# A change to a kernel

A Trainium2 kernel in Tile. Each change is traced through the code before it is run; then its result is given, and at the end why.

## The inputs

From the reference program:

~~~python
D_MODEL = 1024
BATCH = 1
SEQ = 1024
DEPTH = 1
HG_HEADS = 8
HG_EXPAND = 128
HG_KEY_DIM = HG_HEADS * HG_EXPAND
HG_VAL_DIM = D_MODEL
HG_HEAD_V = HG_VAL_DIM // HG_HEADS
HG_CHUNK = 64
ATT_Q_HEADS = 16
ATT_KV_HEADS = 4
ATT_HEAD_DIM = 64
ATT_GROUP = ATT_Q_HEADS // ATT_KV_HEADS
ATT_WIDTH = ATT_Q_HEADS * ATT_HEAD_DIM
KV_WIDTH = ATT_KV_HEADS * ATT_HEAD_DIM
WINDOW = 128
ATT_BLOCK = WINDOW
EPS = 1e-6
IN_SIZES = [
    HG_KEY_DIM,
    HG_KEY_DIM,
    HG_VAL_DIM,
    HG_VAL_DIM,
    ATT_WIDTH,
    KV_WIDTH,
    KV_WIDTH,
    ATT_WIDTH,
    D_MODEL,
    D_MODEL,
]
D_IN = sum(IN_SIZES)
SPLIT_POINTS = [int(s) for s in np.cumsum(IN_SIZES)[:-1]]
kernel_name = "hybrid_hgrn2_swa_sink_gated_block"
_drawn_inputs = setup_inputs
def setup_inputs(seed: int = 0) -> dict:
    key = jax.random.key(seed)
    ks = jax.random.split(key, 12)
    f32 = jnp.float32
    return {
        "x": jax.random.normal(ks[0], (BATCH, SEQ, D_MODEL), f32),
        "norm_w": 1.0 + 0.02 * jax.random.normal(ks[1], (DEPTH, D_MODEL), f32),
        "w_in": jax.random.normal(ks[2], (DEPTH, D_MODEL, D_IN), f32) * D_MODEL ** -0.5,
        "hgrn_lower_bound": 0.1 * jax.random.normal(ks[3], (DEPTH + 1, HG_KEY_DIM), f32),
        "hgrn_norm_w": 1.0 + 0.02 * jax.random.normal(ks[4], (DEPTH, HG_VAL_DIM), f32),
        "w_branch_hgrn": jax.random.normal(ks[5], (DEPTH, HG_VAL_DIM, D_MODEL), f32) * HG_VAL_DIM ** -0.5,
        "attn_sinks": 0.5 * jax.random.normal(ks[6], (DEPTH, ATT_Q_HEADS), f32),
        "w_branch_attn": jax.random.normal(ks[7], (DEPTH, ATT_WIDTH, D_MODEL), f32) * ATT_WIDTH ** -0.5,
        "w_out": jax.random.normal(ks[8], (DEPTH, D_MODEL, D_MODEL), f32) * D_MODEL ** -0.5,
        "final_norm_w": 1.0 + 0.02 * jax.random.normal(ks[9], (D_MODEL,), f32),
    }
def setup_inputs(seed=0):
    import zlib
    import numpy as np
    out = dict(_drawn_inputs(seed))
    spreads = {}
    factors = {'norm_w': 5.613,
     'hgrn_lower_bound': 8.0,
     'hgrn_norm_w': 28.027,
     'attn_sinks': 64.0,
     'final_norm_w': 8.117}
    for name, (base, spread) in spreads.items():
        noise = np.random.default_rng([zlib.crc32(name.encode()), seed]).standard_normal(out[name].shape)
        drawn = base * np.exp(spread * noise) if base else spread * noise
        out[name] = __import__('jax').numpy.asarray(drawn.astype(out[name].dtype))
    for name, factor in factors.items():
        out[name] = (out[name] * factor).astype(out[name].dtype)
    return out
~~~

## The kernel

This version passes the check below.

~~~python
from contextlib import ExitStack
import numpy as np
import concourse.bacc as _bacc
import concourse.bass as bass
import concourse.bass_isa as bass_isa
import concourse.tile as _tile
from concourse import mybir
from concourse._compat import with_exitstack
from concourse.bass_utils import run_bass_kernel_spmd as _run
from concourse.masks import make_identity
F32 = mybir.dt.float32
F16 = mybir.dt.float16
I32 = mybir.dt.int32
U8 = mybir.dt.uint8
AF = mybir.ActivationFunctionType
ALU = mybir.AluOpType
AX = mybir.AxisListType
PSUM = bass.MemoryType.PSUM
P = 128
T = 1024
D = 1024
KT = D // P
NB = T // P
HALF = 512
EPS = 1e-6
NEG = -3.0e38
HQ, HF, HV, HG = 0, 1024, 2048, 3072
AQ, AK, AV, AG = 4096, 5120, 5376, 5632
MH, MA = 6656, 7680
NH = 8
DH = 64
ZS = 2.0**-19
def phys(n):
    return n // 2 if n % 2 == 0 else 4 + n // 2
ROWS = np.concatenate(
    [np.arange(2 * p * P, (2 * p + 1) * P) for p in range(4)]
    + [np.arange((2 * p + 2) * P - 1, (2 * p + 1) * P - 1, -1) for p in range(4)]
)
def view(ap, off, dims):
    base = ap[:, off : off + 1]
    return bass.AP(tensor=base.tensor, offset=base.offset, ap=[base.ap[0]] + dims)
@with_exitstack
def hybrid_block(ctx: ExitStack, tc: _tile.TileContext, x, norm_w, w_in, hlb, hnw, wbh, sinks, wba, w_out, fnw, out):
    nc = tc.nc
    V, A, G, PE, SP = nc.vector, nc.scalar, nc.gpsimd, nc.tensor, nc.sync
    const = ctx.enter_context(tc.tile_pool(name="const", bufs=1))
    wp = ctx.enter_context(tc.tile_pool(name="wp", bufs=3))
    sl = ctx.enter_context(tc.tile_pool(name="sl", bufs=23))
    tiny = ctx.enter_context(tc.tile_pool(name="tiny", bufs=4))
    pj = ctx.enter_context(tc.tile_pool(name="pj", bufs=3, space=PSUM))
    sm = ctx.enter_context(tc.tile_pool(name="sm", bufs=5, space=PSUM))
    uid = [0]
    def nm(s):
        uid[0] += 1
        return f"{s}{uid[0]}"
    def slot(name, shape=None, dt=F32):
        return sl.tile(shape or [P, 1024], dt, tag="s4", name=nm(name))
    def small(name, w, dt=F32, bufs=4):
        return tiny.tile([P, w], dt, tag=f"{name}_{w}", name=nm(name), bufs=bufs)
    def bank(name, pool=None):
        pool = pool or sm
        return pool.tile([P, HALF], F32, tag="bk", name=nm(name))
    def rsqrt(out_ap, in_ap, w):
        h = small("rq_h", w)
        y = small("rq_y", w)
        t = small("rq_t", w)
        yi = small("rq_i", w, I32)
        V.tensor_scalar(yi[:], in_ap.bitcast(I32), 1, None, ALU.logical_shift_right)
        V.tensor_scalar(y[:].bitcast(I32), yi[:], -1.0, float(0x5F3759DF), ALU.mult, ALU.add)
        V.tensor_scalar(h[:], in_ap, -0.5, None, ALU.mult)
        for it in range(3):
            V.tensor_tensor(t[:], y[:], y[:], ALU.mult)
            V.tensor_tensor(t[:], t[:], h[:], ALU.mult)
            dst = out_ap if it == 2 else y[:]
            V.scalar_tensor_tensor(dst, t[:], 1.5, y[:], ALU.add, ALU.mult)
    def pow2_scale(mx, bits):
        r = small("p2_r", 1)
        u = small("p2_u", 1, I32)
        inv = small("p2_inv", 1, bufs=8)
        s = small("p2_s", 1, bufs=8)
        G.partition_all_reduce(r[:], mx, channels=P, reduce_op=bass_isa.ReduceOp.max)
        V.tensor_scalar(r[:], r[:], 1e-30, None, ALU.max)
        V.tensor_scalar(u[:], r[:].bitcast(I32), 0x7F800000, None, ALU.bitwise_and)
        V.tensor_scalar(inv[:], u[:].bitcast(F32), 2.0 ** (1 - bits), None, ALU.mult)
        V.reciprocal(s[:], inv[:])
        return s, inv
    ident = const.tile([P, P], F32, name="ident")
    make_identity(nc, ident[:])
    ones = const.tile([P, 1], F16, name="ones")
    G.memset(ones[:], 1.0)
    nw = const.tile([P, KT], F32, name="nw")
    SP.dma_start(nw[:], norm_w[0].rearrange("(k p) -> p k", p=P))
    xh = const.tile([P, KT, T], F16, name="xh")
    xl = const.tile([P, KT, T], F16, name="xl")
    class Block:
        def __init__(self, src, cols, act_inv):
            self.src, self.cols, self.act_inv = src, cols, act_inv
        def load(self):
            self.raw = wp.tile([P, KT, 256], F32, tag="raw", name=nm("raw"), bufs=2)
            SP.dma_start(self.raw[:], self.src[:, self.cols : self.cols + 256].rearrange("(k p) c -> p k c", p=P))
        def convert(self):
            mx = small("wmx", 1)
            V.tensor_reduce(mx[:], self.raw[:], axis=AX.XY, op=ALU.max, apply_absolute_value=True)
            s, inv = pow2_scale(mx[:], 14)
            self.hi = wp.tile([P, KT, 256], F16, tag="wh", name=nm("wh"), bufs=4)
            self.lo = wp.tile([P, KT, 256], F16, tag="wl", name=nm("wl"), bufs=4)
            A.activation(self.hi[:], self.raw[:], AF.Copy, scale=s[:])
            V.scalar_tensor_tensor(self.lo[:], self.raw[:], s[:], self.hi[:], ALU.mult, ALU.subtract)
            self.wscale_inv = inv
            self.c = None
        def outscale(self):
            if self.c is None:
                self.c = small("wc", 1, bufs=12)
                V.tensor_tensor(self.c[:], self.wscale_inv[:], self.act_inv()[:], ALU.mult)
            return self.c
    class Background:
        def __init__(self):
            self.gens, self.rate, self.acc, self.turn = [], 0.5, 0.0, 0
        def add(self, g):
            self.gens.append(g)
        def step(self, ns):
            self.acc = self.acc + ns * self.rate if self.gens else 0.0
            while self.acc > 0 and self.gens:
                self.acc -= self.one()
        def one(self):
            i = self.turn % len(self.gens)
            try:
                cost = next(self.gens[i])
                self.turn = i + 1
                return cost
            except StopIteration:
                self.gens.pop(i)
                self.turn = i
                return 0.0
        def drain(self):
            while self.gens:
                self.one()
    bg = Background()
    PASSES = ((0, 0), (0, 1), (1, 0))
    def mm_T(ps, blk, ci, act, t0):
        n = 0
        for wi, ai in PASSES:
            w = (blk.hi, blk.lo)[wi]
            for k in range(KT):
                PE.matmul(
                    ps, w[:, k, ci * P : (ci + 1) * P], act(ai, k, t0, HALF), start=(n == 0), stop=(n == 3 * KT - 1)
                )
                n += 1
            bg.step(1710)
    def mm_tok(ps, blk, act, t0, n0=0, ncol=256):
        n = 0
        for wi, ai in PASSES:
            w = (blk.hi, blk.lo)[wi]
            for k in range(KT):
                PE.matmul(
                    ps, act(ai, k, t0, P), w[:, k, n0 : n0 + ncol], start=(n == 0), stop=(n == 3 * KT - 1)
                )
                n += 1
    def xact(ai, k, t0, n):
        return (xh, xl)[ai][:, k, t0 : t0 + n]
    todo = []
    def unit_block(blk, body):
        todo.append((blk, body))
    xinv = []
    def xinv_get():
        return xinv[0]
    nmx = small("nmx", 1)
    V.tensor_reduce(nmx[:], nw[:], axis=AX.X, op=ALU.max, apply_absolute_value=True)
    sx, sxi = pow2_scale(nmx[:], 10)
    sxi_c = const.tile([P, 1], F32, name="sxi_c")
    V.tensor_copy(sxi_c[:], sxi[:])
    xinv.append(sxi_c)
    nws = const.tile([P, KT], F32, name="nws")
    V.tensor_scalar(nws[:], nw[:], sx[:], None, ALU.mult)
    blocks = []
    heads = [dict() for _ in range(NH)]
    ohT, oaT = [None] * NH, [None] * NH
    tmp_tiles = {}
    def half_tmp(name, dt=F32, bufs=3):
        return tiny.tile([P, HALF], dt, tag=name, name=nm(name), bufs=bufs)
    lbc = const.tile([P, NH], F32, name="lbc")
    oml = const.tile([P, NH], F32, name="oml")
    hn = const.tile([P, NH], F32, name="hn")
    snk = const.tile([P, 16], F32, name="snk")
    amask = const.tile([P, 2, 256], F32, name="amask")
    lmask = {}
    sc_bufs = []
    def setup_small():
        l0 = small("l0", NH)
        l1 = small("l1", NH)
        m = small("lm", NH)
        SP.dma_start(l0[:], hlb[0].rearrange("(h p) -> p h", p=P))
        SP.dma_start(l1[:], hlb[1].rearrange("(h p) -> p h", p=P))
        SP.dma_start(hn[:], hnw[0].rearrange("(h p) -> p h", p=P))
        SP.dma_start(snk[:], sinks.broadcast_to([P, 16]))
        V.tensor_tensor(m[:], l0[:], l1[:], ALU.max)
        V.tensor_tensor(l0[:], l0[:], m[:], ALU.subtract)
        V.tensor_tensor(l1[:], l1[:], m[:], ALU.subtract)
        A.activation(l0[:], l0[:], AF.Exp)
        A.activation(l1[:], l1[:], AF.Exp)
        V.tensor_tensor(m[:], l0[:], l1[:], ALU.add)
        V.reciprocal(m[:], m[:])
        V.tensor_tensor(lbc[:], l0[:], m[:], ALU.mult)
        V.tensor_scalar(oml[:], lbc[:], -1.0, 1.0, ALU.mult, ALU.add)
        for c in (1, 2, 4, 8, 16, 32, 64):
            f = small("mk", P)
            G.memset(f[:], 1.0)
            J = 64 // c
            fv = f[:].rearrange("p (j e i) -> p j e i", j=J, e=2)
            G.affine_select(fv, fv, [[-2 * c, J], [-c, 2], [0, c]], ALU.is_ge, 0.0, base=0, channel_multiplier=1)
            G.affine_select(fv, fv, [[2 * c, J], [c, 2], [0, c]], ALU.is_ge, 0.0, base=c - 1, channel_multiplier=-1)
            mk = const.tile([P, HALF], U8, name=f"lmask{c}")
            V.tensor_copy(
                mk[:].rearrange("p (m t) -> p m t", m=4),
                f[:].rearrange("p (o t) -> p o t", o=1).broadcast_to([P, 4, P]),
            )
            lmask[c] = mk
        G.memset(amask[:], 0.0)
        m0, m1 = amask[:, 0], amask[:, 1]
        G.affine_select(m0[:, 0:P], m0[:, 0:P], [[-1, P]], ALU.is_ge, NEG, base=0, channel_multiplier=1)
        G.affine_select(m0[:, P:256], m0[:, P:256], [[-1, P]], ALU.is_ge, NEG, base=P - 2, channel_multiplier=-1)
        G.affine_select(m1[:, 0:P], m1[:, 0:P], [[1, P]], ALU.is_ge, NEG, base=-P, channel_multiplier=1)
        G.affine_select(m1[:, P:256], m1[:, P:256], [[1, P]], ALU.is_ge, NEG, base=0, channel_multiplier=-1)
        for i in range(2):
            s = slot("sc")
            G.memset(s[:], 0.0)
            sc_bufs.append(s)
    def load_x(i):
        xt = slot("xt")
        SP.dma_start(xt[:], x[0, i * P : (i + 1) * P, :])
        return xt
    def norm_x(xt):
        junk = slot("xj")
        ss = small("xss", 1)
        A.activation(junk[:], xt[:], AF.Square, accum_out=ss[:])
        V.tensor_scalar(ss[:], ss[:], 1.0 / D, EPS, ALU.mult, ALU.add)
        r = small("xr", 1)
        rsqrt(r[:], ss[:], 1)
        V.tensor_scalar(xt[:], xt[:], r[:], None, ALU.mult)
    def transpose_x(tiles, half):
        for k in range(KT):
            ps = bank("xT")
            for j in range(4):
                PE.transpose(ps[:, j * P : (j + 1) * P], tiles[j][:, k * P : (k + 1) * P], ident[:])
            dst = slice(half * HALF, (half + 1) * HALF)
            A.activation(xh[:, k, dst], ps[:], AF.Copy, scale=nws[:, k : k + 1])
            V.scalar_tensor_tensor(xl[:, k, dst], ps[:], nws[:, k : k + 1], xh[:, k, dst], ALU.mult, ALU.subtract)
    def u_hf(h0):
        def body(blk):
            c = blk.outscale()
            for i in range(2):
                h = h0 + i
                f, k = slot("f"), slot("k")
                heads[h].update(f=f, k=k)
            for half in range(2):
                for i in range(2):
                    h = h0 + i
                    sli = slice(half * HALF, (half + 1) * HALF)
                    ps = bank("pf", pj)
                    mm_T(ps[:], blk, i, xact, half * HALF)
                    sg = half_tmp("sg", bufs=5)
                    A.activation(sg[:], ps[:], AF.Sigmoid, scale=c[:])
                    f, k = heads[h]["f"], heads[h]["k"]
                    V.tensor_scalar(f[:, sli], sg[:], oml[:, h : h + 1], lbc[:, h : h + 1], ALU.mult, ALU.add)
                    V.tensor_scalar(k[:, sli], f[:, sli], -1.0, 1.0, ALU.mult, ALU.add)
        return body
    def silu_from(ps, c, dst):
        sg = half_tmp("sg", bufs=5)
        A.activation(sg[:], ps[:], AF.Sigmoid, scale=c[:])
        V.scalar_tensor_tensor(dst, ps[:], c[:], sg[:], ALU.mult, ALU.mult)
    def u_hq(h0):
        def body(blk):
            c = blk.outscale()
            for i in range(2):
                heads[h0 + i]["q"] = slot("q")
            for half in range(2):
                for i in range(2):
                    ps = bank("pq", pj)
                    mm_T(ps[:], blk, i, xact, half * HALF)
                    sg = half_tmp("sg", bufs=5)
                    A.activation(sg[:], ps[:], AF.Sigmoid, scale=c[:])
                    q = heads[h0 + i]["q"][:, half * HALF : (half + 1) * HALF]
                    V.scalar_tensor_tensor(q, ps[:], ZS, sg[:], ALU.mult, ALU.mult)
            kap = const.tile([P, 2], F32, name=f"kap{h0}")
            V.tensor_scalar(kap[:, 0:1], c[:], 1.0 / ZS, None, ALU.mult)
            V.tensor_scalar(kap[:, 1:2], kap[:, 0:1], kap[:, 0:1], 1.0 / P, ALU.mult, ALU.mult)
            heads[h0]["kap"] = heads[h0 + 1]["kap"] = kap
        return body
    def tok_units(blk, dsts):
        c = blk.outscale()
        for tp in range(NB // 2):
            ps = bank("pv", pj)
            psv = ps[:].rearrange("p (t n) -> p t n", t=2)
            for i in range(2):
                mm_tok(psv[:, i], blk, xact, (2 * tp + i) * P)
                bg.step(2780)
            for j in range(2):
                A.activation(dsts[j][:, 2 * tp : 2 * tp + 2, :], psv[:, :, j * P : (j + 1) * P], AF.Copy, scale=c[:])
    def u_hv(h0):
        def body(blk):
            for i in range(2):
                heads[h0 + i]["v"] = slot("v", [P, NB, P])
            tok_units(blk, [heads[h0]["v"], heads[h0 + 1]["v"]])
            for i in range(2):
                bg.add(hgrn(h0 + i))
        return body
    def hgrn(h):
        hd = heads[h]
        q, k, f, v, kap = hd["q"], hd["k"], hd["f"], hd["v"], hd["kap"]
        sc = sc_bufs[h % 2]
        qk = slot("qk")
        G.tensor_tensor(qk[:], q[:], k[:], ALU.mult)
        G.tensor_tensor(q[:], q[:], f[:], ALU.mult)
        qkp = slot("qkp", [P, 2, T], F16)
        A.activation(qkp[:, 0], qk[:], AF.Copy)
        V.tensor_tensor(qkp[:, 1], qk[:], qkp[:, 0], ALU.subtract)
        yield 0
        ptot = slot("pt")
        prod, off = f, 0
        for c in (1, 2, 4, 8, 16, 32, 64):
            n = 256 // c
            km = tiny.tile([P, HALF], F32, tag="km", name=nm("km"), bufs=2)
            kdims = [[HALF + c, 2], [2 * c, n], [1, c]]
            qdims = [[HALF - c, 2], [2 * c, n], [1, c]]
            A.activation(view(km, 0, [[c, 2], [2 * c, n], [1, c]]), view(k, 0, kdims), AF.Copy)
            yield 0
            lv = bank("lv")
            for m in range(4):
                PE.matmul(
                    lv[:, m * P : (m + 1) * P].rearrange("p (j e i) -> p j e i", e=2, i=c),
                    km[:, m * P : (m + 1) * P],
                    view(q, m * P + c, [[2 * c, 64 // c], [HALF - c, 2], [1, c]]),
                    start=True,
                    stop=True,
                )
            pdims = [[c, 2], [2 * c, n], [1, c]]
            V.copy_predicated(view(sc, c, qdims), view(lmask[c], 0, pdims), view(lv, 0, pdims))
            po = off if c > 1 else 0
            nb = HALF // c
            G.tensor_tensor(
                view(q, c, qdims), view(q, c, qdims), view(prod, po, [[nb + 1, 2], [2, n], [0, c]]), ALU.mult
            )
            V.tensor_tensor(
                view(k, 0, kdims), view(k, 0, kdims), view(prod, po + 1, [[nb - 1, 2], [2, n], [0, c]]), ALU.mult
            )
            noff = off + 2 * nb if c > 1 else 0
            G.tensor_tensor(
                ptot[:, noff : noff + nb], view(prod, po, [[2, nb]]), view(prod, po + 1, [[2, nb]]), ALU.mult
            )
            prod, off = ptot, noff
            yield 880
        dp = bank("dp")
        for c in range(NB):
            for e in range(2):
                PE.matmul(dp[:, c : c + 1], qkp[:, e, c * P : (c + 1) * P], ones[:], start=(e == 0), stop=(e == 1))
        diag = small("diag", NB)
        V.tensor_copy(diag[:], dp[:, 0:NB])
        kt = slot("kt", [P, NB, P])
        for b in range(2):
            ps = bank("ktp")
            for j in range(4):
                PE.transpose(ps[:, j * P : (j + 1) * P], k[:, (4 * b + j) * P : (4 * b + j + 1) * P], ident[:])
            A.activation(kt[:, 4 * b : 4 * b + 4, :], ps[:].rearrange("p (j d) -> p j d", j=4), AF.Copy)
            yield 450 + 220
        st = slot("st", [P, NB, P])
        ub = [bank("up"), bank("up")]
        def u_of(n):
            b, j = divmod(phys(n), 4)
            return ub[b][:, j * P : (j + 1) * P]
        for b in range(2):
            for j in range(4 - b):
                PE.matmul(ub[b][:, j * P : (j + 1) * P], kt[:, 4 * b + j], v[:, 4 * b + j], start=True, stop=True)
            yield 880
        V.tensor_copy(st[:, 1], u_of(0))
        for n in range(1, NB - 1):
            pn = prod[:, off + phys(n) : off + phys(n) + 1]
            V.scalar_tensor_tensor(st[:, n + 1], st[:, n], pn, u_of(n), ALU.mult, ALU.add)
        yield 0
        o = slot("o", [P, NB, P])
        ss = small("oss", NB)
        for b in range(2):
            ps = bank("op")
            for j in range(4):
                p = 4 * b + j
                n = 2 * j + b
                po_ = ps[:, j * P : (j + 1) * P]
                PE.matmul(po_, sc[:, p * P : (p + 1) * P], v[:, p], start=True, stop=(n == 0))
                if n > 0:
                    PE.matmul(po_, q[:, p * P : (p + 1) * P], st[:, n], start=False, stop=True)
                if j == 1:
                    yield 880
            for j in range(4):
                p = 4 * b + j
                V.scalar_tensor_tensor(
                    o[:, p], v[:, p], diag[:, p : p + 1], ps[:, j * P : (j + 1) * P], ALU.mult, ALU.add
                )
                junk = tiny.tile([P, P], F32, tag="junk", name=nm("junk"), bufs=2)
                A.activation(junk[:], o[:, p], AF.Square, accum_out=ss[:, p : p + 1])
            yield 880
        V.tensor_scalar(ss[:], ss[:], kap[:, 1:2], EPS, ALU.mult, ALU.add)
        rs = small("ors", NB)
        rsqrt(rs[:], ss[:], NB)
        V.tensor_scalar(rs[:], rs[:], kap[:, 0:1], None, ALU.mult)
        G.tensor_tensor(o[:], o[:], rs[:].rearrange("p (c o) -> p c o", o=1).broadcast_to([P, NB, P]), ALU.mult)
        yield 300
        yield 300
        ohT[h] = slot("ohT")
        for b in range(2):
            ps = bank("oT")
            for j in range(4):
                PE.transpose(ps[:, j * P : (j + 1) * P], o[:, 4 * b + j], ident[:])
            A.activation(ohT[h][:, b * HALF : (b + 1) * HALF], ps[:], AF.Copy, scale=hn[:, h : h + 1])
            yield 450
    kk = [None] * 4
    va = [None, None]
    ainv = {}
    def u_ak(blk):
        c = blk.outscale()
        ainv["k"] = const.tile([P, 1], F32, name="akc")
        V.tensor_scalar(ainv["k"][:], c[:], 0.125 / ZS / ZS, None, ALU.mult)
        for g in range(4):
            kk[g] = slot("kk", [P, 2, T], F16)
        for half in range(2):
            sli = slice(half * HALF, (half + 1) * HALF)
            for j in range(2):
                ps = bank("pk", pj)
                mm_T(ps[:], blk, j, xact, half * HALF)
                for e in range(2):
                    g = 2 * j + e
                    rows = slice(e * DH, (e + 1) * DH)
                    for d in range(2):
                        A.activation(kk[g][d * DH : (d + 1) * DH, 0, sli], ps[rows], AF.Copy, scale=ZS)
                    for d in range(2):
                        V.scalar_tensor_tensor(
                            kk[g][d * DH : (d + 1) * DH, 1, sli], ps[rows], ZS, kk[g][rows, 0, sli], ALU.mult,
                            ALU.subtract,
                        )
    def u_av(blk):
        c = blk.outscale()
        ainv["v"] = const.tile([P, 1], F32, name="avc")
        V.tensor_scalar(ainv["v"][:], c[:], 2.0**-14 / ZS, None, ALU.mult)
        for e in range(2):
            va[e] = slot("va", [P, NB, 256], F16)
        for tp in range(NB // 2):
            ps = bank("pv", pj)
            psv = ps[:].rearrange("p (t n) -> p t n", t=2)
            for i in range(2):
                mm_tok(psv[:, i], blk, xact, (2 * tp + i) * P)
                bg.step(2780)
            A.activation(va[0][:, 2 * tp : 2 * tp + 2, :], psv, AF.Copy, scale=ZS)
            V.scalar_tensor_tensor(
                va[1][:, 2 * tp : 2 * tp + 2, :], psv, ZS, va[0][:, 2 * tp : 2 * tp + 2, :], ALU.mult, ALU.subtract
            )
    def u_aq(r):
        def body(blk):
            c = blk.outscale()
            qsc = const.tile([P, 1], F32, name=f"qsc{r}")
            V.tensor_tensor(qsc[:], c[:], ainv["k"][:], ALU.mult)
            qs = [slot("qs", [P, 2, T], F16) for _ in range(2)]
            for half in range(2):
                sli = slice(half * HALF, (half + 1) * HALF)
                for a in range(2):
                    ps = bank("paq", pj)
                    mm_T(ps[:], blk, a, xact, half * HALF)
                    for e in range(2):
                        rows, other = slice(e * DH, (e + 1) * DH), slice((1 - e) * DH, (2 - e) * DH)
                        A.activation(qs[a][rows, e, sli], ps[rows], AF.Copy, scale=ZS)
                        V.scalar_tensor_tensor(
                            qs[a][other, e, sli], ps[rows], ZS, qs[a][rows, e, sli], ALU.mult, ALU.subtract
                        )
            bg.add(attention(r, qs, qsc))
        return body
    def attention(r, qs, qsc):
        oaT[2 * r], oaT[2 * r + 1] = slot("oaT"), slot("oaT")
        sk = snk[:, 4 * r : 4 * r + 4]
        pend = None
        for n in range(NB + 1):
            nxt = None
            if n < NB:
                own = phys(n)
                kbs = [own] if n == 0 else sorted([own, phys(n - 1)])
                nk = P * len(kbs)
                step = P * (kbs[-1] - kbs[0]) or P
                mx = small("amx", 4)
                s = slot("as", [P, 4, 256])
                for a in range(2):
                    ps = bank("as")
                    for e in range(2):
                        i = 2 * a + e
                        dst = ps[:, e * 256 : e * 256 + nk]
                        for w in range(2):
                            PE.matmul(
                                dst.rearrange("p (b k) -> p b k", k=P),
                                qs[a][:, e, own * P : (own + 1) * P],
                                view(kk[r][:, w], kbs[0] * P, [[step, len(kbs)], [1, P]]),
                                start=(w == 0),
                                stop=(w == 1),
                            )
                    for e in range(2):
                        i = 2 * a + e
                        V.tensor_tensor_reduce(
                            s[:, i, 0:nk], ps[:, e * 256 : e * 256 + nk], amask[:, n % 2, 0:nk], qsc[:], NEG, ALU.add,
                            ALU.max, mx[:, i : i + 1],
                        )
                    yield 430
                nm_ = small("anm", 4)
                es = small("aes", 4)
                dn = small("adn", 4)
                V.tensor_tensor(mx[:], mx[:], sk, ALU.max)
                V.tensor_scalar(nm_[:], mx[:], -1.0, None, ALU.mult)
                V.tensor_tensor(es[:], sk, mx[:], ALU.subtract)
                for i in range(4):
                    A.activation(
                        s[:, i, 0:nk], s[:, i, 0:nk], AF.Exp, bias=nm_[:, i : i + 1], accum_out=dn[:, i : i + 1]
                    )
                A.activation(es[:], es[:], AF.Exp)
                V.tensor_tensor(dn[:], dn[:], es[:], ALU.add)
                V.reciprocal(dn[:], dn[:])
                V.tensor_scalar(dn[:], dn[:], ainv["v"][:], None, ALU.mult)
                nxt = (own, kbs, s, dn)
            if pend is not None:
                pown, kbs, p, dn = pend
                pT = slot("pT", [P, 2, 2, HALF], F16)
                for b in range(len(kbs)):
                    ps = bank("pTp")
                    for i in range(4):
                        PE.transpose(ps[:, i * P : (i + 1) * P], p[:, i, b * P : (b + 1) * P], ident[:])
                    A.activation(pT[:, 0, b], ps[:], AF.Copy, scale=2.0**14)
                    V.scalar_tensor_tensor(pT[:, 1, b], ps[:], 2.0**14, pT[:, 0, b], ALU.mult, ALU.subtract)
                    yield 450
                ps = bank("pv")
                for i in range(4):
                    terms = [(b, pi, vi) for b in range(len(kbs)) for pi, vi in PASSES]
                    for t, (b, pi, vi) in enumerate(terms):
                        PE.matmul(
                            ps[:, i * DH : (i + 1) * DH],
                            pT[:, pi, b, i * P : (i + 1) * P],
                            va[vi][:, kbs[b], r * DH : (r + 1) * DH],
                            start=(t == 0),
                            stop=(t == len(terms) - 1),
                        )
                o = tiny.tile([P, 256], F32, tag="ao", name=nm("ao"), bufs=2)
                V.tensor_tensor(
                    o[:].rearrange("p (i d) -> p i d", i=4),
                    ps[:, 0:256].rearrange("p (i d) -> p i d", i=4),
                    dn[:].rearrange("p (i o) -> p i o", o=1).broadcast_to([P, 4, DH]),
                    ALU.mult,
                )
                yield 860
                ps2 = bank("oaT")
                for g in range(2):
                    PE.transpose(ps2[:, g * P : (g + 1) * P], o[:, g * P : (g + 1) * P], ident[:])
                for g in range(2):
                    V.tensor_copy(oaT[2 * r + g][:, pown * P : (pown + 1) * P], ps2[:, g * P : (g + 1) * P])
                yield 220
            pend = nxt
    gmx = {}
    def u_gate(store, key, i0):
        def body(blk):
            c = blk.outscale()
            if key not in gmx:
                gmx[key] = const.tile([P, KT], F32, name=f"gmx_{key}")
            for half in range(2):
                for i in range(2):
                    ps = bank("pg", pj)
                    mm_T(ps[:], blk, i, xact, half * HALF)
                    z = half_tmp("gz", bufs=2)
                    silu_from(ps, c, z[:])
                    dst = store[i0 + i][:, half * HALF : (half + 1) * HALF]
                    G.tensor_tensor(dst, dst, z[:], ALU.mult)
            for i in range(2):
                V.tensor_reduce(
                    gmx[key][:, i0 + i : i0 + i + 1], store[i0 + i][:], axis=AX.X, op=ALU.max,
                    apply_absolute_value=True,
                )
        return body
    split = {}
    def split_branch(store, key):
        m = small("bmx", 1)
        V.tensor_reduce(m[:], gmx[key][:], axis=AX.X, op=ALU.max)
        s, inv = pow2_scale(m[:], 14)
        ic = const.tile([P, 1], F32, name=f"inv_{key}")
        V.tensor_copy(ic[:], inv[:])
        parts = []
        for i in range(KT):
            hl = slot("hl", [P, 2, 2, HALF], F16)
            src = store[i][:].rearrange("p (f t) -> p f t", f=2)
            A.activation(hl[:, :, 0], src, AF.Copy, scale=s[:])
            V.scalar_tensor_tensor(hl[:, :, 1], src, s[:], hl[:, :, 0], ALU.mult, ALU.subtract)
            parts.append(hl)
        split[key] = (parts, ic)
    def bact(key):
        def get(ai, k, t0, n):
            half, o = divmod(t0, HALF)
            return split[key][0][k][:, half, ai, o : o + n]
        return get
    merged = [None] * KT
    mmx = [None, None]
    sgs = {}
    def merge_step(name, blk, d0, half):
        c = blk.outscale()
        act = {"mh": xact, "ma": xact, "yh": bact("h"), "ya": bact("a")}[name]
        sli = slice(half * HALF, (half + 1) * HALF)
        for i in range(2):
            ps = bank("pm", pj)
            mm_T(ps[:], blk, i, act, half * HALF)
            if name in ("mh", "ma"):
                sgs[half, i] = half_tmp("sg", bufs=5)
                A.activation(sgs[half, i][:], ps[:], AF.Sigmoid, scale=c[:])
            elif name == "yh":
                V.scalar_tensor_tensor(merged[d0 + i][:, sli], ps[:], c[:], sgs[half, i][:], ALU.mult, ALU.mult)
            else:
                z = half_tmp("gz", bufs=2)
                V.scalar_tensor_tensor(z[:], ps[:], c[:], sgs[half, i][:], ALU.mult, ALU.mult)
                m = merged[d0 + i][:, sli]
                G.tensor_tensor(m, m, z[:], ALU.add)
                V.tensor_reduce(
                    mmx[half][:, d0 + i : d0 + i + 1], m, axis=AX.X, op=ALU.max, apply_absolute_value=True
                )
    def u_merge(name, d0):
        def body(blk):
            if name == "yh":
                for i in range(2):
                    merged[d0 + i] = slot("mg")
            for half in range(2):
                merge_step(name, blk, d0, half)
        return body
    mh_, ml_ = [None] * 2, [None] * 2
    minv = [None, None]
    def split_merged(half):
        m = small("mmx", 1)
        V.tensor_reduce(m[:], mmx[half][:], axis=AX.X, op=ALU.max)
        s, inv = pow2_scale(m[:], 14)
        ic = const.tile([P, 1], F32, name=f"minv{half}")
        V.tensor_copy(ic[:], inv[:])
        minv[half] = ic
        sli = slice(half * HALF, (half + 1) * HALF)
        mh_[half] = []
        for kk in range(KT):
            hl = split["h"][0][kk][:, half]
            A.activation(hl[:, 0], merged[kk][:, sli], AF.Copy, scale=s[:])
            V.scalar_tensor_tensor(hl[:, 1], merged[kk][:, sli], s[:], hl[:, 0], ALU.mult, ALU.subtract)
            mh_[half].append(hl)
    def mact(ai, k, t0, n):
        half, o = divmod(t0, HALF)
        return mh_[half][k][:, ai, o : o + n]
    xt = [load_x(i) for i in range(4)]
    seq = []
    for h0 in range(0, NH, 2):
        seq.append((Block(w_in[0], HF + h0 * P, xinv_get), u_hf(h0)))
        seq.append((Block(w_in[0], HQ + h0 * P, xinv_get), u_hq(h0)))
        seq.append((Block(w_in[0], HV + h0 * P, xinv_get), u_hv(h0)))
    seq.append((Block(w_in[0], AK, xinv_get), u_ak))
    seq.append((Block(w_in[0], AV, xinv_get), u_av))
    n_att = len(seq)
    for r in range(4):
        seq.append((Block(w_in[0], AQ + 256 * r, xinv_get), u_aq(r)))
        seq.append((Block(w_in[0], HG + 256 * r, xinv_get), u_gate(ohT, "h", 2 * r)))
    n_gate_h = len(seq)
    inv_h = lambda: split["h"][1]
    inv_a = lambda: split["a"][1]
    def gate_a(r):
        seq.append((Block(w_in[0], AG + 256 * r, xinv_get), u_gate(oaT, "a", 2 * r)))
    def merges(d0, names):
        for name in names:
            src, col, inv = {
                "mh": (w_in[0], MH, xinv_get),
                "yh": (wbh[0], 0, inv_h),
                "ma": (w_in[0], MA, xinv_get),
                "ya": (wba[0], 0, inv_a),
            }[name]
            seq.append((Block(src, col + d0 * P, inv), u_merge(name, d0)))
    gate_a(0)
    gate_a(1)
    merges(0, ("mh", "yh"))
    n_last_round = len(seq)
    gate_a(2)
    gate_a(3)
    n_gate_a = len(seq)
    merges(0, ("ma", "ya"))
    for d0 in (2, 4):
        merges(d0, ("mh", "yh", "ma", "ya"))
    n_last = len(seq)
    merges(6, ("mh", "yh", "ma", "ya"))
    n_out = len(seq)
    for i in range(4):
        seq.append((Block(w_out[0], i * 256, None), None))
    n_load, n_conv = [0], [0]
    def loads(upto):
        while n_load[0] < min(upto, len(seq)):
            seq[n_load[0]][0].load()
            n_load[0] += 1
    def converts(upto):
        while n_conv[0] < min(upto, len(seq)):
            loads(n_conv[0] + 1)
            seq[n_conv[0]][0].convert()
            n_conv[0] += 1
    loads(1)
    xt2 = [load_x(i) for i in range(4, 8)]
    loads(2)
    for t in xt:
        norm_x(t)
    converts(1)
    transpose_x(xt, 0)
    for t in xt2:
        norm_x(t)
    transpose_x(xt2, 1)
    setup_small()
    for half in range(2):
        mmx[half] = const.tile([P, KT], F32, name=f"mmx{half}")
    for i in range(n_last):
        blk, body = seq[i]
        loads(i + 3)
        converts(i + 2)
        bg.rate = 0.45 if i < n_att else 0.6
        if i == n_att:
            bg.drain()
        if i == n_last_round:
            bg.drain()
        body(blk)
        if i + 1 == n_gate_h:
            split_branch(ohT, "h")
        if i + 1 == n_gate_a:
            split_branch(oaT, "a")
    converts(n_out)
    loads(n_out + 2)
    for i in range(2):
        merged[6 + i] = slot("mg")
    for half in range(2):
        for e, name in enumerate(("mh", "yh", "ma", "ya")):
            merge_step(name, seq[n_last + e][0], 6, half)
            if half == 1:
                converts(n_out + e + 1)
                loads(n_out + e + 3)
        split_merged(half)
    fw = slot("fw")
    SP.dma_start(fw[:], fnw.rearrange("(o d) -> o d", o=1).broadcast_to([P, D]))
    for half in range(2):
        xr, ss = [], []
        for j in range(4):
            tb = 4 * half + j
            t = slot("xr")
            SP.dma_start(t[:], x[0, tb * P : (tb + 1) * P, :])
            xr.append(t)
            ss.append(small("fss", 2, bufs=8))
        occ = []
        for e in range(4):
            cc = small("occ", 1, bufs=8)
            V.tensor_tensor(cc[:], seq[n_out + e][0].wscale_inv[:], minv[half][:], ALU.mult)
            occ.append(cc)
        yf = [slot("yf") for _ in range(4)]
        for n in range(2):
            for j in range(4):
                tb = 4 * half + j
                ps = bank("po", pj)
                for e in range(2):
                    mm_tok(ps[:, e * 256 : (e + 1) * 256], seq[n_out + 2 * n + e][0], mact, tb * P)
                for e in range(2):
                    sli = slice(n * HALF + e * 256, n * HALF + (e + 1) * 256)
                    V.scalar_tensor_tensor(
                        xr[j][:, sli], ps[:, e * 256 : (e + 1) * 256], occ[2 * n + e][:], xr[j][:, sli], ALU.mult,
                        ALU.add,
                    )
                sli = slice(n * HALF, (n + 1) * HALF)
                junk = half_tmp("gz", bufs=2)
                A.activation(junk[:], xr[j][:, sli], AF.Square, accum_out=ss[j][:, n : n + 1])
                G.tensor_tensor(yf[j][:, sli], xr[j][:, sli], fw[:, sli], ALU.mult)
                if n == 1:
                    sq = small("fsq", 1)
                    V.tensor_tensor(sq[:], ss[j][:, 0:1], ss[j][:, 1:2], ALU.add)
                    V.tensor_scalar(sq[:], sq[:], 1.0 / D, EPS, ALU.mult, ALU.add)
                    rr = small("fr", 1)
                    rsqrt(rr[:], sq[:], 1)
                    A.activation(yf[j][:, 0:HALF], yf[j][:, 0:HALF], AF.Copy, scale=rr[:])
                    V.tensor_scalar(yf[j][:, HALF:], yf[j][:, HALF:], rr[:], None, ALU.mult)
                    SP.dma_start(out[0, tb * P : (tb + 1) * P, :], yf[j][:])
ORDER = (
    "x",
    "norm_w",
    "w_in",
    "hgrn_lower_bound",
    "hgrn_norm_w",
    "w_branch_hgrn",
    "attn_sinks",
    "w_branch_attn",
    "w_out",
    "final_norm_w",
)
def kernel(**inputs):
    arrays = {n: np.asarray(inputs[n]) for n in ORDER}
    arrays["x"] = np.ascontiguousarray(arrays["x"][:, ROWS])
    nc = _bacc.Bacc("TRN2", target_bir_lowering=False, num_devices=1)
    args = [
        nc.dram_tensor(f"in_{n}_dram", a.shape, mybir.dt.from_np(a.dtype), kind="ExternalInput").ap()
        for n, a in arrays.items()
    ]
    out = nc.dram_tensor("out_0_dram", arrays["x"].shape, F32, kind="ExternalOutput").ap()
    with _tile.TileContext(nc, schedule_with_timeline_sim=True) as tc:
        hybrid_block(tc, *args, out)
    nc.finalize()
    res = _run(nc, [{f"in_{n}_dram": a for n, a in arrays.items()}], core_ids=[0])
    got = res.results[0]["out_0_dram"]
    y = np.empty_like(got)
    y[:, ROWS] = got
    return y
~~~

## The check

Each version is built for the chip and then run in the instruction-level simulator with its race detector on. The run must end, and the outputs must be finite and agree with the reference within bounds. A version can fail by a data race, a semaphore race, a deadlock, NaN or inf, wrong values, a read of memory that it has not written, or a refusal by the build. The simulator fills memory that was never written with NaN and refuses most reads of bytes that still belong to an earlier tile. Tile gives a tile its slot at its first write; tiles of one tag take their slots in the order in which the code first writes them, while other ready work may be reordered; a deadlock over slots is found when the kernel is built.

## Change 1, to the kernel above

~~~diff
--- before.py
+++ after.py
@@ -45,7 +45,7 @@
     V, A, G, PE, SP = nc.vector, nc.scalar, nc.gpsimd, nc.tensor, nc.sync
     const = ctx.enter_context(tc.tile_pool(name="const", bufs=1))
     wp = ctx.enter_context(tc.tile_pool(name="wp", bufs=3))
-    sl = ctx.enter_context(tc.tile_pool(name="sl", bufs=23))
+    sl = ctx.enter_context(tc.tile_pool(name="sl", bufs=25))
     tiny = ctx.enter_context(tc.tile_pool(name="tiny", bufs=4))
     pj = ctx.enter_context(tc.tile_pool(name="pj", bufs=3, space=PSUM))
     sm = ctx.enter_context(tc.tile_pool(name="sm", bufs=5, space=PSUM))
@@ -102,8 +102,8 @@
             mx = small("wmx", 1)
             V.tensor_reduce(mx[:], self.raw[:], axis=AX.XY, op=ALU.max, apply_absolute_value=True)
             s, inv = pow2_scale(mx[:], 14)
-            self.hi = wp.tile([P, KT, 256], F16, tag="wh", name=nm("wh"), bufs=4)
-            self.lo = wp.tile([P, KT, 256], F16, tag="wl", name=nm("wl"), bufs=4)
+            self.hi = wp.tile([P, KT, 256], F16, tag="wh", name=nm("wh"), bufs=3)
+            self.lo = wp.tile([P, KT, 256], F16, tag="wl", name=nm("wl"), bufs=3)
             A.activation(self.hi[:], self.raw[:], AF.Copy, scale=s[:])
             V.scalar_tensor_tensor(self.lo[:], self.raw[:], s[:], self.hi[:], ALU.mult, ALU.subtract)
             self.wscale_inv = inv
@@ -115,7 +115,7 @@
             return self.c
     class Background:
         def __init__(self):
-            self.gens, self.rate, self.acc, self.turn = [], 0.5, 0.0, 0
+            self.gens, self.rate, self.acc, self.turn, self.window = [], 0.5, 0.0, 0, 2
         def add(self, g):
             self.gens.append(g)
         def step(self, ns):
@@ -123,7 +123,7 @@
             while self.acc > 0 and self.gens:
                 self.acc -= self.one()
         def one(self):
-            i = self.turn % len(self.gens)
+            i = self.turn % min(self.window, len(self.gens))
             try:
                 cost = next(self.gens[i])
                 self.turn = i + 1
@@ -636,10 +636,10 @@
         minv[half] = ic
         sli = slice(half * HALF, (half + 1) * HALF)
         mh_[half] = []
-        for kk in range(KT):
-            hl = split["h"][0][kk][:, half]
-            A.activation(hl[:, 0], merged[kk][:, sli], AF.Copy, scale=s[:])
-            V.scalar_tensor_tensor(hl[:, 1], merged[kk][:, sli], s[:], hl[:, 0], ALU.mult, ALU.subtract)
+        for kc in range(KT):
+            hl = split["a"][0][kc][:, half]
+            A.activation(hl[:, 0], merged[kc][:, sli], AF.Copy, scale=s[:])
+            V.scalar_tensor_tensor(hl[:, 1], merged[kc][:, sli], s[:], hl[:, 0], ALU.mult, ALU.subtract)
             mh_[half].append(hl)
     def mact(ai, k, t0, n):
         half, o = divmod(t0, HALF)
@@ -650,38 +650,45 @@
         seq.append((Block(w_in[0], HF + h0 * P, xinv_get), u_hf(h0)))
         seq.append((Block(w_in[0], HQ + h0 * P, xinv_get), u_hq(h0)))
         seq.append((Block(w_in[0], HV + h0 * P, xinv_get), u_hv(h0)))
+    inv_h = lambda: split["h"][1]
+    inv_a = lambda: split["a"][1]
+    def gate(key, r):
+        col, store = (HG, ohT) if key == "h" else (AG, oaT)
+        seq.append((Block(w_in[0], col + 256 * r, xinv_get), u_gate(store, key, 2 * r)))
+    def merge(name, d0):
+        src, col, inv = {
+            "mh": (w_in[0], MH, xinv_get),
+            "yh": (wbh[0], 0, inv_h),
+            "ma": (w_in[0], MA, xinv_get),
+            "ya": (wba[0], 0, inv_a),
+        }[name]
+        seq.append((Block(src, col + d0 * P, inv), u_merge(name, d0)))
+    gate("h", 0)
+    gate("h", 1)
+    gate("h", 2)
     seq.append((Block(w_in[0], AK, xinv_get), u_ak))
+    n_heads = len(seq)
+    gate("h", 3)
+    n_gate_h = len(seq)
     seq.append((Block(w_in[0], AV, xinv_get), u_av))
+    for d0 in range(0, KT, 2):
+        merge("mh", d0)
+        merge("yh", d0)
     n_att = len(seq)
     for r in range(4):
         seq.append((Block(w_in[0], AQ + 256 * r, xinv_get), u_aq(r)))
-        seq.append((Block(w_in[0], HG + 256 * r, xinv_get), u_gate(ohT, "h", 2 * r)))
-    n_gate_h = len(seq)
-    inv_h = lambda: split["h"][1]
-    inv_a = lambda: split["a"][1]
-    def gate_a(r):
-        seq.append((Block(w_in[0], AG + 256 * r, xinv_get), u_gate(oaT, "a", 2 * r)))
-    def merges(d0, names):
-        for name in names:
-            src, col, inv = {
-                "mh": (w_in[0], MH, xinv_get),
-                "yh": (wbh[0], 0, inv_h),
-                "ma": (w_in[0], MA, xinv_get),
-                "ya": (wba[0], 0, inv_a),
-            }[name]
-            seq.append((Block(src, col + d0 * P, inv), u_merge(name, d0)))
-    gate_a(0)
-    gate_a(1)
-    merges(0, ("mh", "yh"))
+    gate("a", 0)
+    gate("a", 1)
+    gate("a", 2)
     n_last_round = len(seq)
-    gate_a(2)
-    gate_a(3)
+    gate("a", 3)
     n_gate_a = len(seq)
-    merges(0, ("ma", "ya"))
-    for d0 in (2, 4):
-        merges(d0, ("mh", "yh", "ma", "ya"))
+    for d0 in range(0, KT - 2, 2):
+        merge("ma", d0)
+        merge("ya", d0)
     n_last = len(seq)
-    merges(6, ("mh", "yh", "ma", "ya"))
+    merge("ma", KT - 2)
+    merge("ya", KT - 2)
     n_out = len(seq)
     for i in range(4):
         seq.append((Block(w_out[0], i * 256, None), None))
@@ -712,10 +719,8 @@
         blk, body = seq[i]
         loads(i + 3)
         converts(i + 2)
-        bg.rate = 0.45 if i < n_att else 0.6
-        if i == n_att:
-            bg.drain()
-        if i == n_last_round:
+        bg.rate, bg.window = (0.45, 2) if i < n_att else (0.8, 1)
+        if i in (n_heads, n_last_round):
             bg.drain()
         body(blk)
         if i + 1 == n_gate_h:
@@ -724,56 +729,52 @@
             split_branch(oaT, "a")
     converts(n_out)
     loads(n_out + 2)
-    for i in range(2):
-        merged[6 + i] = slot("mg")
     for half in range(2):
-        for e, name in enumerate(("mh", "yh", "ma", "ya")):
-            merge_step(name, seq[n_last + e][0], 6, half)
-            if half == 1:
-                converts(n_out + e + 1)
-                loads(n_out + e + 3)
+        for e, name in enumerate(("ma", "ya")):
+            merge_step(name, seq[n_last + e][0], KT - 2, half)
+            if half == 0 and e == 0:
+                converts(n_out + 1)
+                loads(n_out + 3)
+            elif half == 1:
+                converts(n_out + 2 + e)
+                loads(n_out + 4)
         split_merged(half)
     fw = slot("fw")
     SP.dma_start(fw[:], fnw.rearrange("(o d) -> o d", o=1).broadcast_to([P, D]))
-    for half in range(2):
-        xr, ss = [], []
-        for j in range(4):
-            tb = 4 * half + j
-            t = slot("xr")
-            SP.dma_start(t[:], x[0, tb * P : (tb + 1) * P, :])
-            xr.append(t)
-            ss.append(small("fss", 2, bufs=8))
-        occ = []
-        for e in range(4):
-            cc = small("occ", 1, bufs=8)
-            V.tensor_tensor(cc[:], seq[n_out + e][0].wscale_inv[:], minv[half][:], ALU.mult)
-            occ.append(cc)
-        yf = [slot("yf") for _ in range(4)]
-        for n in range(2):
-            for j in range(4):
-                tb = 4 * half + j
-                ps = bank("po", pj)
-                for e in range(2):
-                    mm_tok(ps[:, e * 256 : (e + 1) * 256], seq[n_out + 2 * n + e][0], mact, tb * P)
-                for e in range(2):
-                    sli = slice(n * HALF + e * 256, n * HALF + (e + 1) * 256)
-                    V.scalar_tensor_tensor(
-                        xr[j][:, sli], ps[:, e * 256 : (e + 1) * 256], occ[2 * n + e][:], xr[j][:, sli], ALU.mult,
-                        ALU.add,
-                    )
-                sli = slice(n * HALF, (n + 1) * HALF)
-                junk = half_tmp("gz", bufs=2)
-                A.activation(junk[:], xr[j][:, sli], AF.Square, accum_out=ss[j][:, n : n + 1])
-                G.tensor_tensor(yf[j][:, sli], xr[j][:, sli], fw[:, sli], ALU.mult)
-                if n == 1:
-                    sq = small("fsq", 1)
-                    V.tensor_tensor(sq[:], ss[j][:, 0:1], ss[j][:, 1:2], ALU.add)
-                    V.tensor_scalar(sq[:], sq[:], 1.0 / D, EPS, ALU.mult, ALU.add)
-                    rr = small("fr", 1)
-                    rsqrt(rr[:], sq[:], 1)
-                    A.activation(yf[j][:, 0:HALF], yf[j][:, 0:HALF], AF.Copy, scale=rr[:])
-                    V.tensor_scalar(yf[j][:, HALF:], yf[j][:, HALF:], rr[:], None, ALU.mult)
-                    SP.dma_start(out[0, tb * P : (tb + 1) * P, :], yf[j][:])
+    xr, ss, yf = [], [], []
+    for tb in range(NB):
+        t = slot("xr")
+        SP.dma_start(t[:], x[0, tb * P : (tb + 1) * P, :])
+        xr.append(t)
+        ss.append(small("fss", 2, bufs=8))
+    for n in range(2):
+        if n == 1:
+            converts(n_out + 4)
+        for tb in range(NB):
+            half = tb // 4
+            ps = bank("po", pj)
+            for e in range(2):
+                mm_tok(ps[:, e * 256 : (e + 1) * 256], seq[n_out + 2 * n + e][0], mact, tb * P)
+            for e in range(2):
+                sli = slice(n * HALF + e * 256, n * HALF + (e + 1) * 256)
+                cc = small("occ", 1, bufs=8)
+                V.tensor_tensor(cc[:], seq[n_out + 2 * n + e][0].wscale_inv[:], minv[half][:], ALU.mult)
+                V.scalar_tensor_tensor(
+                    xr[tb][:, sli], ps[:, e * 256 : (e + 1) * 256], cc[:], xr[tb][:, sli], ALU.mult, ALU.add
+                )
+            sli = slice(n * HALF, (n + 1) * HALF)
+            y = half_tmp("gz", bufs=2)
+            A.activation(y[:], xr[tb][:, sli], AF.Square, accum_out=ss[tb][:, n : n + 1])
+            G.tensor_tensor(xr[tb][:, sli], xr[tb][:, sli], fw[:, sli], ALU.mult)
+            if n == 1:
+                sq = small("fsq", 1)
+                V.tensor_tensor(sq[:], ss[tb][:, 0:1], ss[tb][:, 1:2], ALU.add)
+                V.tensor_scalar(sq[:], sq[:], 1.0 / D, EPS, ALU.mult, ALU.add)
+                rr = small("fr", 1)
+                rsqrt(rr[:], sq[:], 1)
+                A.activation(xr[tb][:, 0:HALF], xr[tb][:, 0:HALF], AF.Copy, scale=rr[:])
+                V.tensor_scalar(xr[tb][:, HALF:], xr[tb][:, HALF:], rr[:], None, ALU.mult)
+                SP.dma_start(out[0, tb * P : (tb + 1) * P, :], xr[tb][:])
 ORDER = (
     "x",
     "norm_w",
~~~

### Trace

1. The hunks, in order:
   - Pool `sl` goes from 23 to 25 buffers of tag `s4` (4 KiB per partition each).
   - Tags `wh` and `wl` go from 4 to 3 buffers each.
   - `Background` gains `window`, and `one()` takes its index modulo `min(window, len(gens))`.
   - `split_merged` writes into `split["a"]` instead of `split["h"]`; `kk` is renamed `kc`.
   - `seq` is rebuilt: heads 0-11, HG gates 12-14, AK 15, HG gate 16, AV 17, mh/yh 18-25, AQ 26-29, AG gates 30-33, ma/ya 34-39, last ma/ya 40-41, w_out 42-45.
   - The rate becomes 0.45 or 0.8, the window 2 or 1, with drains at 16 and 33.
   - The tail runs only ma/ya for d0=6, with a new convert schedule.
   - The output loop is n-outer over 8 `xr` tiles, in place, without `yf`.

2. Space. `sl` adds 2 × 4096 = 8192 bytes. `wh` and `wl` lose one buffer of KT·256·2 = 4096 bytes each, also 8192. The net is zero, and no new tag or const tile appears. Closed.

3. Weight buffers at 3. In the loop, `converts(i + 2)` leaves blocks i and i+1 live. At i=39 block 40 is converted, then `converts(n_out)` converts 41: live 40, 41. `loads(44)` fills raw 42 and 43. After ma half 0, `converts(43)` gives live 40, 41, 42, which is 3; `loads(45)` takes raw 42's buffer. After ma half 1 (last use of 40), `converts(44)` converts 43; `loads(46)` takes raw 43's. After ya half 1 (last use of 41), `converts(45)` gives 42, 43, 44. At n=1 `converts(46)` converts 45, after all eight n=0 trips have read 42 and 43. Every new tile finds one whose last reader stands earlier in the code. No cycle.

4. Are the `ohT` tiles finished before their gates? One `hgrn` costs 7·880+1340+1760+3520+600+900 = 14280, a pair 28560. A round of three blocks supplies 0.45·(20520+20520+22240) = 28476. By the end of block 11 the shortfall over three pairs is at most 252, and block 12 alone supplies 9234. The window serves the oldest first, so heads 4 and 5 end in block 12, before gate 14 reads `ohT[4]`. Heads 6 and 7 are drained at 16, before gate 16. `split_branch(ohT, "h")` follows body 16, with all eight `gmx` columns written.

5. Can two generators sharing `sc_bufs[h % 2]` overlap harmfully under window 2? If head 1 ends first, `gens` could hold 0 and 2. The lag at an add is at most 252 for the pair, so head 0 would have only the final `ohT` transposes left. Its `sc` reads finish five yields before its end, while head 2 first writes `sc` in its third resumption. With a leftover head, the even head of the next pair starts first, so it stays ahead of its odd partner. Closed by the yields after the `op` loop.

6. PSUM tag `bk` in `sm`, 5 buffers. A head holds at most two banks over a yield (`ub`); two heads hold 4, which leaves one for transient tiles. Attention holds none over a yield. Closed.

7. `s4` slots, head phase. Worst is block 10: two running heads at q, k, v, ptot and qkp (later kt) make 10, `sc` 2, `ohT` 4, new f and k 4, new q 2: 22. Block 11 reaches 22 as well. AK: `ohT` up to 8, `sc` 2, `kk` 4, a few `o`. After `split_branch`: `kk` 4 + `hl` 8, then `va` 2 and merged 8: 22. All fit in 25.

8. `s4` slots, attention. After block 25 the `h` parts are dead, since `split_merged` no longer uses them. The base is `kk` 4, `va` 2, merged 8: 14. One attention costs 22270: n=0 860, n=1 2390, n=2..7 2840 each, n=8 1980. It holds `oaT` 2, `qs` 2, `s` 2, `pT` 1, so 7. A block supplies 16416, and the first `qs` write comes after 4104.
   - Block 27: 14+7+2 = 23.
   - Block 28: `qs[0]` of r=2 is first written at 20520, beyond the end of n=7 (20290), where `qs` of r=0 and `kk[0]` are dead. Later: 13+2+7+2 = 24.
   - Block 29: does r=3 push it to 26? `qs[0]` is written at 36936, attention 1 at 14666, inside n=6: kk 3, va 2, merged 8, oaT0 2, attention 7, qs2 2, qs3 1 = 25. The second `qs` tile comes at 41040, attention 1 at 18770. The n=7 scores end at 14610+2840+860 = 18310, so both `qs` tiles of r=1 are dead. The count stays under 26.
   - Attention 2: kk 2, va 2, merged 8, oaT 4, 7, qs3 2 = 25. Attention 3: 11+6+7 = 24.
   The pool is exactly full twice and never over. Overshoot of `acc` only moves attention further on.

9. Are the `oaT` tiles ready? Attentions 0 and 1 total 44540 against 49248 supplied by the end of block 29; three total 66810 against 82080 by the end of 31. Gate 30 reads r=0, 31 reads r=1, 32 reads r=2; 33 follows the drain. `split_branch(oaT, "a")` then needs at most 8 merged + 8 `oaT` + 8 `hl` = 24.

10. Merge scratch. mh writes four `sg` tiles and the yh right after reads them; 5 buffers hold them and no generator runs there. ma and ya repeat the pattern. `merged` is allocated in `u_merge("yh", d0)` for d0=0..6, so d0=6 exists before the tail adds to it. The `mmx[half]` columns 0..7 are all written by ya before `split_merged(half)`.

11. `split_merged(0)` overwrites `split["a"][0][kc][:, 0]` while ya half 1 is still to come. `bact` reads `[:, half, ai, ...]`, so only index 1 is read later; every half-0 read precedes the overwrite in code and Tile orders it. `split_merged(1)` follows the last ya. `mact` reads the same layout.

12. Output loop. Slots: `hl` 8, `fw` 1, `xr` 8, and merged 8 if still live, 25. `fss` has 8 tiles in 8 buffers. `p2_inv` holds four block inverses plus one transient from `split_merged`, of 8. `half = tb // 4` picks `minv[half]`, matching `divmod(t0, HALF)` in `mact`. Square reads the un-weighted half before `G.tensor_tensor` multiplies it by `fw` in place; then `rr` scales both halves, then the DMA stores. The product equals the old one. GpSimd touches SBUF only, as the Trainium skill's PSUM page requires.

13. PSUM groups in `po` run one after another in disjoint columns of a bank. The skill says `first_mm` clears bits, not data, so group e=0's finished sums survive group e=1's start.

14. Weighing. No fault was found. The riskiest point is the full `s4` pool in blocks 29 and 30. It is closed by qs1's death at 18310, before the second r=3 tile at 41040−22270 = 18770, and by `kk[r]` dying with each attention. The forecast is a pass, with an over-full pool deadlock as the remaining risk.

Verdict before the run: it passes the check (chance of passing: 88 in 100).

### Result

The version passed the check.

## Why change 1 passed

A near version deadlocked:

~~~text
DeadlockException: Deadlock detected!
Tile oaT1164_7508 (needed by I-7710, InstTensorCopy from kernel.py::554) is waiting for a slot of tag 's4' of pool 'sl' (bufs=25); all of that tag's slots are held by as1176_7580, as1179_7589, kk758_4610, kk759_4611, kk760_4612, mg841_5306, mg842_5307, mg873_5558, mg874_5559, mg905_5810, mg906_5811, mg937_6062, mg938_6063, oaT1071_6950, oaT1072_6951, oaT1163_7507, oaT971_6341, oaT972_6342, qs1068_6939, qs1069_6940, qs1160_7496, qs968_6330, qs969_6331, va810_4956, va811_4957.
[cut]
~~~

From that version to this one:

~~~diff
--- before.py
+++ after.py
@@ -116,5 +116,5 @@
     class Background:
         def __init__(self):
-            self.gens, self.rate, self.acc, self.turn = [], 0.5, 0.0, 0
+            self.gens, self.rate, self.acc, self.turn, self.window = [], 0.5, 0.0, 0, 2
         def add(self, g):
             self.gens.append(g)
@@ -124,5 +124,5 @@
                 self.acc -= self.one()
         def one(self):
-            i = self.turn % len(self.gens)
+            i = self.turn % min(self.window, len(self.gens))
             try:
                 cost = next(self.gens[i])
@@ -720,5 +720,5 @@
         loads(i + 3)
         converts(i + 2)
-        bg.rate = 0.45 if i < n_att else 0.8
+        bg.rate, bg.window = (0.45, 2) if i < n_att else (0.8, 1)
         if i in (n_heads, n_last_round):
             bg.drain()
~~~

The tightest place is pool `sl`, `bufs=25`, tag `s4`, while attention bodies run in the background of the AQ and AG blocks. One open attention holds two `oaT`, two `qs`, two `as` and one `pT`. With `(0.8, 1)` and `i = self.turn % min(self.window, len(self.gens))`, attention r+1 starts only after r has ended. Its `oaT` pair is therefore not written while r still needs its `qs`. Counted by yields, the peaks are then exactly 25: first 3 `kk` + 2 `va` + 8 `mg` + 2 `oaT` + 7 + 3 `qs`, later 2 + 2 + 8 + 4 + 7 + 2.

The near version takes `self.turn % len(self.gens)`, so every attention already added gets a turn. Its message lists 3 `kk`, 2 `va`, 8 `mg`, 5 `oaT`, 5 `qs` and 2 `as`, which is 25, with `oaT1164_7508` waiting. The `oaT` and `qs` names each fall in three groups. An attention is added after its AQ body and first runs inside the next one, so each `oaT` pair is numbered just after the next attention's `qs` pair. The `oaT` tiles are therefore those of attentions 0, 1 and 2, and the `qs` tiles those of 1, 2 and 3. Attention 0's `qs` and one `kk` are already gone, so attentions 1 and 2 are the ones running together. The deciding rule is in the message: a tile waits until a slot of its tag is free. That no holder can be released first is the builder's finding; the printed part does not show the whole cycle.

The trace in hindsight. The forecast was right. Step 8 decided it: attention cost 22270, supply 16416 per block, and peaks of 25 slots, with step 14 naming the full pool as the remaining risk. Step 8 runs the attentions one after another without quoting the window line that makes them so, although step 1 lists it; that line is what the near version lacks. The pass settles the doubts over slots, the three `wh` and `wl` buffers and the reuse of `split["a"]` for the checker; it settles nothing about the chip. The near version's failure came at build time, so it gives no program.

To carry over. When background generators share a fixed slot tag, count the slots for the number of generators the scheduler lets be open at once, and find the line that limits that number before trusting a count made for one at a time.
